# A change to a kernel

A Trainium2 kernel in Tile for eight cores. Each change is traced through the code before it is run; then its result is given, and at the end why.

## The inputs

From the reference program:

~~~python
D_MODEL = 2048
BATCH = 1
SEQ = 1024
DEPTH = 1
DEC_BATCH = 1
DEC_SEQ = 256
PAST_LEN = 128
GRID_W = 64
NA_HEADS = 8
NA_HEAD_DIM = 128
NA_WIDTH = NA_HEADS * NA_HEAD_DIM
NA_WIN_ROWS = 8
NA_WIN_COLS = 16
ML_HEADS = 4
ML_HEAD_DIM = 256
ML_WIDTH = ML_HEADS * ML_HEAD_DIM
ML_CHUNK = 64
ML_CONV_W = 5
MIX_WIDTH = NA_WIDTH + ML_WIDTH
N_GATE_COLS = 2 * 2 * ML_HEADS
PROJ_COLS = 4 * NA_WIDTH + 5 * ML_WIDTH + N_GATE_COLS
RMS_EPS = 1e-6
kernel_name = 'hymba_na2d_mlstm_bidir_encoder'
_drawn_inputs = setup_float32
def setup_float32(seed: int = 0) -> dict:
    key = jax.random.key(0)
    ks = jax.random.split(key, 12)
    nrm = jax.random.normal
    x_prompt = nrm(ks[0], (BATCH, SEQ, D_MODEL), jnp.float32)
    x_sample = nrm(ks[1], (DEC_BATCH, DEC_SEQ, D_MODEL), jnp.float32)
    ln_w = 1.0 + 0.02 * nrm(ks[2], (DEPTH, D_MODEL), jnp.float32)
    w_in = nrm(ks[3], (DEPTH, D_MODEL, PROJ_COLS), jnp.float32) * (D_MODEL ** -0.5)
    na_rpb = 0.1 * nrm(ks[4], (DEPTH, NA_HEADS, 2 * NA_WIN_ROWS - 1, 2 * NA_WIN_COLS - 1), jnp.float32)
    ml_conv_w = nrm(ks[5], (DEPTH, ML_CONV_W, 2 * ML_WIDTH), jnp.float32) * (ML_CONV_W ** -0.5)
    ml_conv_b = 0.02 * nrm(ks[6], (DEPTH, 2 * ML_WIDTH), jnp.float32)
    ig_b = 0.1 * nrm(ks[7], (DEPTH, 2, 1, ML_HEADS), jnp.float32)
    fg_b = jnp.linspace(3.0, 6.0, ML_HEADS, dtype=jnp.float32)[None, None, None, :] + 0.1 * nrm(ks[8], (DEPTH, 2, 1, ML_HEADS), jnp.float32)
    ml_gate_b = jnp.concatenate([ig_b, fg_b], axis=2)
    ml_norm_w = 1.0 + 0.02 * nrm(ks[9], (DEPTH, ML_WIDTH), jnp.float32)
    w_out = nrm(ks[10], (DEPTH, MIX_WIDTH, D_MODEL), jnp.float32) * (MIX_WIDTH ** -0.5)
    final_norm_w = 1.0 + 0.02 * nrm(ks[11], (D_MODEL,), jnp.float32)
    return {'x_prompt': x_prompt, 'x_sample': x_sample, 'ln_w': ln_w, 'w_in': w_in, 'na_rpb': na_rpb,
            'ml_conv_w': ml_conv_w, 'ml_conv_b': ml_conv_b, 'ml_gate_b': ml_gate_b, 'ml_norm_w': ml_norm_w,
            'w_out': w_out, 'final_norm_w': final_norm_w}
def setup_float32(seed=0):
    import zlib
    import numpy as np
    out = dict(_drawn_inputs(seed))
    spreads = {}
    factors = {'ln_w': 6.038, 'na_rpb': 7.48, 'ml_conv_b': 8.0, 'ml_norm_w': 8.0, 'final_norm_w': 2.903}
    for name, (base, spread) in spreads.items():
        noise = np.random.default_rng([zlib.crc32(name.encode()), seed]).standard_normal(out[name].shape)
        drawn = base * np.exp(spread * noise) if base else spread * noise
        out[name] = __import__('jax').numpy.asarray(drawn.astype(out[name].dtype))
    for name, factor in factors.items():
        out[name] = (out[name] * factor).astype(out[name].dtype)
    return out
def setup_inputs():
    return {k: jnp.asarray(v).astype(jnp.bfloat16) for k, v in setup_float32(0).items()}
~~~

## The kernel

This version passes the check below.

~~~python
import math
import concourse.tile as tile
import concourse.bass as bass
from concourse import mybir
from concourse.masks import make_identity
from concourse.libnrt import PhysicalAddress, get_dma_mask_from_physical, logical_to_physical_core_id
from concourse.kernels.custom_comms.operand import DstId, remote_transfer
A = mybir.AluOpType
F = mybir.ActivationFunctionType
AX = mybir.AxisListType
bf = mybir.dt.bfloat16
f32 = mybir.dt.float32
G8 = [list(range(8))]
LN64 = math.log(64.0)
NEG = -1.0e30
TT = 1280
NCH = [(0, 512), (512, 512), (1024, 256)]
POOL = mybir.EngineType.Pool
def engines(src, dst, taken, count):
    free = get_dma_mask_from_physical(src, dst) & ~taken
    mine = [e for e in range(16) if free >> e & 1][:count]
    assert len(mine) == count
    return sum(1 << e for e in mine)
def input_shard_spec():
    return {
        "na_rpb": (None, ("core_a", "core_b", "hbm"), None, None),
        "ml_gate_b": (None, None, None, ("core_a", "core_b")),
        "ml_norm_w": (None, ("core_a", "core_b", "hbm")),
    }
def kernel(tc, ins, outs):
    nc = tc.nc
    xp, xs = ins["x_prompt"], ins["x_sample"]
    hp = tc.high_priority
    V, S, P, Q, T = nc.vector, nc.scalar, nc.gpsimd, nc.sync, nc.tensor
    pid = Q.partition_id()
    pida = S.partition_id()
    pidv = V.partition_id()
    w_in = ins["w_in"][0].rearrange("(k p) c -> p k c", p=128)
    w_out = ins["w_out"][0].rearrange("(k p) c -> p k c", p=128)
    d_rs = nc.dram_tensor("d_rs", [TT], f32)
    d_g2 = nc.dram_tensor("d_g2", [2, TT], f32)
    d_rpb = nc.dram_tensor("d_rpb", [15, 128], bf)
    with tc.sbuf_pool(name="sb", bufs=1) as sb, tc.psum_pool(name="pj", bufs=8) as pj, \
            tc.manual_schedule(engines={mybir.EngineType.PE, mybir.EngineType.SP}):
        def tl(shape, dt, name, tag=None, bufs=None):
            kw = {}
            if tag is not None:
                kw["tag"] = tag
            if bufs is not None:
                kw["bufs"] = bufs
            return sb.tile(shape, dt, name=name, **kw)
        def ps_tile(name):
            return pj.tile([128, 512], f32, name=name, tag="pj")
        def tp_tile(name):
            return pj.tile([128, 512], f32, name=name, tag="pj")[:].bitcast(bf)
        def after(later, earlier):
            tc.add_manual_dep(later.ins, earlier.ins.name, mybir.DependencyInfo(mybir.DependencyClass.NoSync, mybir.DependencyReason.DATA),
                              reason="activation table order")
        xT = tl([128, 16, TT], bf, "xT", tag="xT", bufs=1)
        w1 = tl([128, 16, 384], bf, "w1", tag="w1", bufs=1)
        w3a = tl([128, 16, 272], bf, "w3a", tag="w3", bufs=1)
        w2 = tl([128, 16, 256], bf, "w2", tag="w2", bufs=1)
        lnb = tl([128, 16], bf, "lnb")
        lnw = tl([128, 16], f32, "lnw")
        xo = tl([128, 2, 2048], bf, "xo", tag="big", bufs=1)
        with nc.allow_non_contiguous_dma(reason="small"):
            S.dma_start(out=lnb[:], in_=ins["ln_w"][0].rearrange("(k p) -> p k", p=128))
        V.tensor_copy(out=lnw[:], in_=lnb[:])
        for (k0, k1) in ((0, 1), (1, 2), (2, 4), (4, 6), (6, 8), (8, 10), (10, 13), (13, 16)):
            Q.dma_start_transpose(out=xT[:, k0:k1, 0:1024], in_=xp[0, :, k0 * 128:k1 * 128])
        for k0 in (0, 8):
            Q.dma_start_transpose(out=xT[:, k0:k0 + 8, 1024:1280], in_=xs[0, :, k0 * 128:(k0 + 8) * 128])
        for k in range(16):
            V.tensor_scalar(out=xT[:, k, 0:1024], in0=xT[:, k, 0:1024], scalar1=lnw[:, k:k + 1], scalar2=None, op0=A.mult)
        for k in range(16):
            V.tensor_scalar(out=xT[:, k, 1024:1280], in0=xT[:, k, 1024:1280], scalar1=lnw[:, k:k + 1], scalar2=None, op0=A.mult)
        W1C = (4096, 5120, 0)
        for (k0, k1) in ((0, 2), (2, 6), (6, 11), (11, 16)):
            for i, base in enumerate(W1C):
                S.dma_start(out=w1[:, k0:k1, i * 128:(i + 1) * 128], in_=w_in[:, k0:k1, bass.ds(pida * 128 + base, 128)])
            if k0 == 6:
                for h in range(2):
                    S.dma_start(out=xo[h * 64:(h + 1) * 64, 0, :], in_=xp[0, bass.ds(pida * 64 + h * 512, 64), :])
                S.dma_start(out=xo[0:32, 1, :], in_=xs[0, bass.ds(pida * 32, 32), :])
        Q.dma_start(out=w3a[:, :, 128:256], in_=w_in[:, :, bass.ds(pid * 128 + 6144, 128)])
        with nc.allow_non_contiguous_dma(reason="gate columns"):
            Q.dma_start(out=w3a[:, :, 256:272], in_=w_in[:, :, 9216:9232])
        Q.dma_start(out=w3a[:, :, 0:128], in_=w_in[:, :, bass.ds(pid * 128 + 2048, 128)])
        idb = tl([128, 128], bf, "idb")
        make_identity(nc, idb[:])
        idf = tl([128, 128], f32, "idf")
        make_identity(nc, idf[:])
        nhalf = tl([128, 16], f32, "nhalf")
        P.memset(nhalf[:], -0.5)
        nln = tl([128, 1], f32, "nln")
        P.memset(nln[:], -LN64)
        epst = tl([128, 1], f32, "epst")
        P.memset(epst[:], 1e-6)
        sqt = tl([128, 2 * 1282], bf, "sqt", tag="t5", bufs=2)
        ss = tl([128, 2], f32, "ss")
        P.memset(ss[:], 1.0)
        S.activation(sqt[:, 0:2048], xo[:, 0, :], F.Square, accum_out=ss[:, 0:1])
        S.activation(sqt[0:32, 0:2048], xo[0:32, 1, :], F.Square, accum_out=ss[0:32, 1:2])
        with hp():
            V.tensor_scalar(out=ss[:], in0=ss[:], scalar1=1.0 / 2048, scalar2=1e-6, op0=A.mult, op1=A.add)
        P.tensor_tensor(out=ss[:], in0=ss[:], in1=nhalf[:, 0:2], op=A.pow)
        rg = tl([128, 8, 2], f32, "rg")
        with tc.collective(replica_groups=G8, shared_outs=[rg[:]], sems=1) as cc:
            (s0,) = cc.sems
            n = cc.remote_dma_broadcast_einops(rg[:], ss[:], remote_sem=s0, repeat="R p b -> S p R b")
            cc.wait_inc(s0, n, acquire=[rg[:]])
        cwb = tl([128, 2, 6], bf, "cwb")
        gbb = tl([128, 4], bf, "gbb")
        mnb = tl([128, 1], bf, "mnb")
        rp = tl([15, 128], bf, "rp", tag="kw", bufs=4)
        P.memset(rp[:], 0.0)
        with nc.allow_non_contiguous_dma(reason="small"):
            for i in range(2):
                Q.dma_start(out=cwb[:, i, 0:5], in_=ins["ml_conv_w"][0].rearrange("j f -> f j")[bass.ds(pid * 128 + i * 1024, 128), :])
                Q.dma_start(out=cwb[:, i, 5:6], in_=ins["ml_conv_b"].rearrange("o f -> f o")[bass.ds(pid * 128 + i * 1024, 128), :])
            Q.dma_start(out=gbb[:], in_=ins["ml_gate_b"][:].rearrange("o a b c -> (o a b c)").partition_broadcast(128))
            Q.dma_start(out=mnb[:], in_=ins["ml_norm_w"][:].rearrange("o f -> f o"))
            Q.dma_start(out=rp[:, 48:79], in_=ins["na_rpb"][0, 0])
        cw = tl([128, 2, 6], f32, "cw")
        V.tensor_copy(out=cw[:], in_=cwb[:])
        mnw = tl([128, 1], f32, "mnw")
        V.tensor_copy(out=mnw[:], in_=mnb[:])
        rsb = tl([128, TT], f32, "rsb")
        rs = tl([128, 10], f32, "rs")
        with nc.allow_non_contiguous_dma(reason="small"):
            for h in range(2):
                Q.dma_start(out=d_rs[h * 512:(h + 1) * 512].rearrange("(r t) -> t r", t=64), in_=rg[h * 64:(h + 1) * 64, :, 0])
            Q.dma_start(out=d_rs[1024:1280].rearrange("(r t) -> t r", t=32), in_=rg[0:32, :, 1])
            Q.dma_start(out=rsb[:], in_=d_rs[:].partition_broadcast(128))
            Q.dma_start(out=rs[:], in_=d_rs[:].rearrange("(b p) -> p b", p=128))
        for i, base in enumerate((1024, 3072)):
            Q.dma_start(out=w2[:, :, i * 128:(i + 1) * 128], in_=w_in[:, :, bass.ds(pid * 128 + base, 128)])
        Q.dma_start(out=d_rpb[:], in_=rp[:])
        mrt = tl([128, 1282], f32, "mrt", tag="t5", bufs=2)
        mr = mrt[:, 0:512].bitcast(bf).rearrange("p (s c) -> p s c", c=64)
        P.memset(mr, 0.0)
        toe = bass.AP(d_rpb[:].tensor, 0, [[1, 64], [128, 15], [1, 64]])
        with nc.allow_non_contiguous_dma(reason="toeplitz"):
            Q.dma_start(out=mr[0:64, 0:15, :], in_=toe)
            Q.dma_start(out=mr[64:128, 1:16, :], in_=toe)
        rs2 = tl([128, 10], f32, "rs2")
        V.tensor_scalar(out=rs2[:], in0=rs[:], scalar1=0.5, scalar2=None, op0=A.mult)
        bk = [ps_tile(f"p1_{i}") for i in range(8)]
        p1 = [[bk[2 * i][:, :], bk[2 * i + 1][:, :], bk[6 + i // 2][:, (i % 2) * 256:(i % 2) * 256 + 256]] for i in range(3)]
        for (n0, n1) in ((0, 2), (2, 3)):
            for k in range(16):
                for i in range(3):
                    for n in range(n0, n1):
                        o, l = NCH[n]
                        T.matmul(p1[i][n][:, 0:l], lhsT=w1[:, k, i * 128:(i + 1) * 128], rhs=xT[:, k, o:o + l],
                                 start=(k == 0 and not (i == 1 and n == 2)), stop=(k == 15), skip_group_check=(i < 2 and n == 2))
        rawt = tl([128, 5160], bf, "rawt", tag="call", bufs=1)
        raw = rawt[:, 0:2560].rearrange("p (a t) -> p a t", a=2)
        rawq = rawt[:, 2560:5120].bitcast(f32)
        nq = tl([128, 2, TT], bf, "nq")
        rwn = tl([128, 2, 1286], bf, "rwn", tag="rw", bufs=1)
        P.memset(rwn[:, :, 0:2], 0.0)
        P.memset(rwn[:, :, 1026:1028], 0.0)
        P.memset(rwn[:, :, 1284:1286], 0.0)
        for i in range(2):
            for n, (o, l) in enumerate(NCH):
                po = o + (2 if n < 2 else 4)
                if n == 1:
                    V.tensor_copy(out=raw[:, i, o:o + l], in_=p1[i][n])
                else:
                    S.activation(raw[:, i, o:o + l], p1[i][n], F.Copy)
                V.tensor_tensor(out=rwn[:, i, po:po + l], in0=raw[:, i, o:o + l], in1=rsb[:, o:o + l], op=A.mult)
        for n, (o, l) in enumerate(NCH):
            if n == 1:
                V.tensor_copy(out=rawq[:, o:o + l], in_=p1[2][n])
            else:
                S.activation(rawq[:, o:o + l], p1[2][n], F.Copy)
        vv = tl([128, 10, 258], bf, "vv")
        P.memset(vv[:, :, 256:257], 1.0)
        gt = tl([128, 10, 16], f32, "gt")
        for b in range(10):
            p3 = ps_tile(f"p3_{b}")
            for k in range(16):
                T.matmul(p3[:, 0:272], lhsT=xT[:, k, b * 128:(b + 1) * 128], rhs=w3a[:, k, :], start=(k == 0), stop=(k == 15))
            S.activation(vv[:, b, 0:256], p3[:, 0:256], F.Copy, scale=rs[:, b:b + 1])
            S.activation(gt[:, b, :], p3[:, 256:272], F.Copy, scale=rs[:, b:b + 1])
        w3b = tl([128, 16, 384], bf, "w3b", tag="w1", bufs=1)
        for i, base in enumerate((7168, 8192)):
            Q.dma_start(out=w3b[:, :, i * 128:(i + 1) * 128], in_=w_in[:, :, bass.ds(pid * 128 + base, 128)])
        woa = tl([128, 6, 2048], bf, "woa")
        for k in range(6):
            Q.dma_start(out=woa[:, k, :], in_=w_out[:, k, :])
        ag = tl([128, 2, TT], bf, "ag", tag="wt", bufs=1)
        qk = tl([128, 4, TT], bf, "qk", tag="qk", bufs=1)
        tanhs = []
        def silu2(i, acc):
            th = tl([128, 1282], f32, f"th{i}", tag="t5", bufs=2)
            tanhs.append(S.activation(th[:], acc[:], F.Tanh, scale=0.5))
            V.scalar_tensor_tensor(out=ag[:, i, 0:1024], in0=th[:, 0:1024], scalar=1.0, in1=acc[:, 0:1024], op0=A.add, op1=A.mult)
            V.scalar_tensor_tensor(out=ag[:, i, 1024:1280], in0=th[:, 1026:1282], scalar=1.0, in1=acc[:, 1026:1282], op0=A.add, op1=A.mult)
        def conv_q():
            acc = tl([128, 1282], f32, "acc0", tag="qs0", bufs=1)
            S.activation(acc[:], rwn[:, 0, 0:1282], F.Identity, bias=cw[:, 0, 5:6], scale=cw[:, 0, 0:1])
            for j in range(1, 5):
                V.scalar_tensor_tensor(out=acc[:], in0=rwn[:, 0, j:j + 1282], scalar=cw[:, 0, j:j + 1], in1=acc[:], op0=A.mult, op1=A.add)
            silu2(0, acc)
        def conv_k():
            dg = tl([128, 5, 128], bf, "dg", tag="sx", bufs=2)
            for j in range(5):
                V.tensor_scalar(out=dg[:, j, :], in0=idb[:], scalar1=cw[:, 1, j:j + 1], scalar2=None, op0=A.mult)
            acc = tl([128, 1282], f32, "acc1", tag="qs1", bufs=1)
            for (o, l) in ((0, 428), (428, 428), (856, 426)):
                pcv = ps_tile(f"pcv{o}")
                for j in range(5):
                    T.matmul(pcv[:, 0:l], lhsT=dg[:, j, :], rhs=rwn[:, 1, o + j:o + j + l], start=(j == 0), stop=(j == 4))
                S.activation(acc[:, o:o + l], pcv[:, 0:l], F.Identity, bias=cw[:, 1, 5:6])
            silu2(1, acc)
        conv_q()
        V.scalar_tensor_tensor(out=nq[:, 0, :], in0=rawq, scalar=128.0 ** -0.5, in1=rsb[:], op0=A.mult, op1=A.mult)
        def nak(n):
            o, l = NCH[n]
            p2 = ps_tile(f"p2_{n}")
            for k in range(16):
                T.matmul(p2[:, 0:l], lhsT=w2[:, k, 0:128], rhs=xT[:, k, o:o + l], start=(k == 0), stop=(k == 15))
            V.tensor_tensor(out=nq[:, 1, o:o + l], in0=p2[:, 0:l], in1=rsb[:, o:o + l], op=A.mult)
        sgt = tl([128, TT], bf, "sgt")
        def s4(n):
            o, l = NCH[n]
            p4 = ps_tile(f"p4_{n}")
            for k in range(16):
                T.matmul(p4[:, 0:l], lhsT=w2[:, k, 128:256], rhs=xT[:, k, o:o + l], start=(k == 0), stop=(k == 15))
            gx = tl([128, 1282], f32, f"gx{n}", tag="t5", bufs=2)
            V.tensor_tensor(out=gx[:, 0:l], in0=p4[:, 0:l], in1=rsb[:, o:o + l], op=A.mult)
            tanhs.append(S.activation(gx[:, 512:512 + l], gx[:, 0:l], F.Tanh, scale=0.5))
            V.scalar_tensor_tensor(out=sgt[:, o:o + l], in0=gx[:, 512:512 + l], scalar=1.0, in1=gx[:, 0:l], op0=A.add, op1=A.mult)
        mb = tl([128, 16, 64], bf, "mb")
        flip = tl([128, 128], bf, "flip", tag="mt", bufs=2)
        P.memset(flip[:], 0.0)
        for i in (63, 191):
            P.affine_select(out=flip[:], in_=flip[:], pattern=[[1, 128]], compare_op=A.not_equal, fill=1.0, base=-i, channel_multiplier=1)
        for i in range(2):
            pf = ps_tile(f"pf{i}")
            T.matmul(pf[:], lhsT=flip[:], rhs=mr[:, i * 8:(i + 1) * 8, :].rearrange("p s c -> p (s c)"), start=True, stop=True)
            S.activation(mb[:, i * 8:(i + 1) * 8, :].rearrange("p s c -> p (s c)"), pf[:], F.Copy)
        for h in range(2):
            m = mb[h * 64:(h + 1) * 64]
            P.affine_select(out=m[:, :, 0:48], in_=m[:, :, 0:48], pattern=[[0, 16], [1, 48]], compare_op=A.is_ge, fill=NEG,
                            base=8, channel_multiplier=-1)
            P.affine_select(out=m[:, :, 16:64], in_=m[:, :, 16:64], pattern=[[0, 16], [-1, 48]], compare_op=A.is_ge, fill=NEG,
                            base=7 - 16, channel_multiplier=1)
        mi = tl([128, 9, 64], bf, "mi")
        P.tensor_copy(out=mi[:], in_=mb[:, 3:12, :])
        P.memset(mi[0:64, 8:9, :], NEG)
        P.memset(mi[64:128, 0:1, :], NEG)
        oz = tl([128, 10, 128], bf, "oz")
        def ozb(b):
            p5 = ps_tile(f"p5_{b}")
            for k in range(16):
                T.matmul(p5[:, 0:256], lhsT=xT[:, k, b * 128:(b + 1) * 128], rhs=w3b[:, k, 0:256], start=(k == 0), stop=(k == 15))
            tz = tl([128, 1282], f32, f"tz{b}", tag="t5", bufs=2)
            tanhs.append(S.activation(tz[:, 0:256], p5[:, 0:256], F.Tanh, scale=rs2[:, b:b + 1]))
            V.scalar_tensor_tensor(out=tz[:, 128:256], in0=tz[:, 128:256], scalar=1.0, in1=p5[:, 128:256], op0=A.add, op1=A.mult)
            V.scalar_tensor_tensor(out=oz[:, b, :], in0=tz[:, 0:128], scalar=1.0, in1=tz[:, 128:256], op0=A.add, op1=A.mult)
        callt = tl([128, 5160], bf, "callt", tag="call", bufs=1)
        call = callt[:].rearrange("p (d c r e) -> p d c r e", d=2, c=10, r=2)
        def score(c):
            sl = slice(c * 128, (c + 1) * 128)
            pS = ps_tile(f"pS{c}")
            for r in range(2):
                T.matmul(pS[:, 0:128], lhsT=qkv[:, 1, r, sl], rhs=qkv[:, 0, r, sl], start=(r == 0), stop=(r == 1))
            V.tensor_tensor(out=wt[:, :, sl], in0=pS[:, 0:128].unsqueeze(1).to_broadcast([128, 2, 128]), in1=wt[:, :, sl], op=A.mult)
        orders = [([0, 1, 2, 3, 4, 5, 6, 7], [7, 6, 5, 4, 3, 2, 1, 0]), ([8, 9], [9, 8])]
        steps = [(d, o[st], o[st + 1], st) for seq in orders for st in range(len(seq[0]) - 1) for d, o in enumerate(seq)]
        kws, cfs = {}, {}
        def kwk(i):
            d, c, nx, st = steps[i]
            sl = slice(c * 128, (c + 1) * 128)
            pK = tp_tile(f"pK{i}")
            for r in range(2):
                T.transpose(pK[:, r * 128:(r + 1) * 128], qkv[:, 1, r, sl], idb[:])
            kw = tl([128, 256], bf, f"kw{i}", tag="kw", bufs=4)
            if d == 0:
                V.tensor_scalar(out=kw[:], in0=pK[:, 0:256], scalar1=ka[:, d, c:c + 1], scalar2=None, op0=A.mult)
            else:
                S.activation(kw[:], pK[:, 0:256], F.Copy, scale=ka[:, d, c:c + 1])
            kws[i] = kw
        def upd(i):
            d, c, nx, st = steps[i]
            kw = kws.pop(i)
            pU = ps_tile(f"pU{i}")
            for r in range(2):
                T.matmul(pU[:, r * 129:(r + 1) * 129], lhsT=kw[:, r * 128:(r + 1) * 128], rhs=vv[:, c, 128:257], start=True, stop=True)
            cf = tl([128, 258], f32, f"cf{i}", tag=f"cf{d}", bufs=2)
            if st == 0:
                V.tensor_copy(out=cf[:], in_=pU[:, 0:258])
            else:
                V.scalar_tensor_tensor(out=cf[:], in0=cfs[d][:], scalar=gdec[:, d, c:c + 1], in1=pU[:, 0:258], op0=A.mult, op1=A.add)
            cfs[d] = cf
            S.activation(call[:, d, nx].rearrange("p r e -> p (r e)"), cf[:], F.Copy)
        hsb = tl([128, 10, 128], f32, "hsb", tag="ag", bufs=1)
        hss = tl([128, 10], f32, "hss")
        firsts = [(0, 8), (7, 9)]
        def outc(c):
            sl = slice(c * 128, (c + 1) * 128)
            pN = ps_tile(f"pN{c}")
            for d in range(2):
                o = pN[:, d * 129:(d + 1) * 129]
                inter = c not in firsts[d]
                if inter:
                    for r in range(2):
                        T.matmul(o, lhsT=qs[d][:, r, sl], rhs=call[:, d, c, r, :], start=(r == 0), stop=False)
                T.matmul(o, lhsT=wt[:, d, sl], rhs=vv[:, c, 128:257], start=not inter, stop=True)
            pv = pN[:, 0:258].rearrange("p (d e) -> p d e", d=2)
            dn = tl([128, 2], f32, f"dn{c}", tag="dn", bufs=2)
            S.activation(dn[:], pv[:, :, 128], F.Abs)
            V.tensor_tensor(out=dn[:], in0=dn[:], in1=en[:, :, c], op=A.max)
            V.reciprocal(dn[:], dn[:])
            h0 = tl([128, 128], f32, f"h0{c}", tag="sx", bufs=2)
            S.activation(h0[:], pN[:, 0:128], F.Copy, scale=dn[:, 0:1])
            V.scalar_tensor_tensor(out=hsb[:, c, :], in0=pN[:, 129:257], scalar=dn[:, 1:2], in1=h0[:], op0=A.mult, op1=A.add)
            S.activation(h0[:], hsb[:, c, :], F.Square, accum_out=hss[:, c:c + 1])
        atA = tl([128, 8, 96], bf, "atA")
        atB = tl([128, 8, 64], bf, "atB")
        def na_keys(t):
            if t in (0, 1):
                return 0, 512, 7 - 2 * t
            if t in (6, 7):
                return 512, 512, 15 - 2 * t
            if t < 8:
                return (2 * t - 4) * 64, 576, None
            return 1024, 256, 7 - 2 * (t - 8)
        prs, pts = {}, {}
        def na1(t):
            k0, nk, a = na_keys(t)
            sx = tl([128, 640], f32, f"sx{t}", tag="sx", bufs=2)
            st2 = tl([128, 4], f32, f"st{t}", tag="st", bufs=3)
            halves = [(0, nk)] if nk <= 512 else [(0, 320), (320, 256)]
            for (o, l) in halves:
                pq = ps_tile(f"pq{t}_{o}")
                T.matmul(pq[:, 0:l], lhsT=nq[:, 0, t * 128:(t + 1) * 128], rhs=nq[:, 1, k0 + o:k0 + o + l], start=True, stop=True)
                bias = mi[:, o // 64:(o + l) // 64, :] if a is None else mb[:, a + o // 64:a + (o + l) // 64, :]
                V.tensor_tensor_reduce(out=sx[:, o:o + l], in0=pq[:, 0:l], in1=bias.rearrange("p r c -> p (r c)"), scale=1.0,
                                       scalar=(-3.0e38 if o == 0 else st2[:, 0:1]), op0=A.add, op1=A.max,
                                       accum_out=(st2[:, 0:1] if o == 0 else st2[:, 1:2]))
            V.tensor_scalar(out=st2[:, 2:3], in0=(st2[:, 0:1] if nk <= 512 else st2[:, 1:2]), scalar1=-1.0, scalar2=None, op0=A.mult)
            pr = tl([128, 576], bf, f"pr{t}", tag="pr", bufs=3)
            S.activation(pr[:, 0:nk], sx[:, 0:nk], F.Exp, bias=st2[:, 2:3], accum_out=st2[:, 3:4])
            V.reciprocal(st2[:, 3:4], st2[:, 3:4])
            V.tensor_scalar(out=pr[:, 0:nk], in0=pr[:, 0:nk], scalar1=st2[:, 3:4], scalar2=0.5, op0=A.mult, op1=A.mult)
            prs[t] = pr
        def na2(t):
            k0, nk, a = na_keys(t)
            pr = prs.pop(t)
            nb = (nk + 127) // 128
            ptp = tp_tile(f"ptp{t}")
            pt = tl([128, 5, 128], bf, f"pt{t}", tag="pt", bufs=2)
            for j in range(nb):
                kk = min(128, nk - j * 128)
                T.transpose(ptp[0:kk, j * 128:(j + 1) * 128], pr[:, j * 128:j * 128 + kk], idb[:])
            nf = nk // 128
            S.activation(pt[:, 0:nf, :].rearrange("p j q -> p (j q)"), ptp[:, 0:nf * 128], F.Copy)
            if nb > nf:
                V.tensor_copy(out=pt[0:64, nf, :], in_=ptp[0:64, nf * 128:nb * 128])
            pts[t] = pt
        def na3(t):
            k0, nk, a = na_keys(t)
            pt = pts.pop(t)
            nb = (nk + 127) // 128
            pa = ps_tile(f"pa{t}")
            for j in range(nb):
                kk = min(128, nk - j * 128)
                T.matmul(pa[:, 0:128], lhsT=vv[0:kk, k0 // 128 + j, 0:128], rhs=pt[0:kk, j, :], start=(j == 0), stop=(j == nb - 1))
            sg = sgt[:, t * 128:(t + 1) * 128]
            if t < 4:
                dst, w = atA[:, 2 * t:2 * t + 2, 0:64], 64
            elif t < 8:
                dst, w = atB[:, 2 * t - 8:2 * t - 6, :], 64
            else:
                dst, w = atA[:, 4 * (t - 8):4 * (t - 8) + 4, 64:96], 32
            V.tensor_tensor(out=dst, in0=pa[:, 0:128].rearrange("p (s q) -> p s q", q=w), in1=sg.rearrange("p (s q) -> p s q", q=w), op=A.mult)
        nat = [8, 9, 0, 1, 2, 3, 4, 5, 6, 7]
        oord = [3, 4, 2, 5, 1, 6, 0, 7, 8, 9]
        ones = tl([128, 128], bf, "ones")
        P.memset(ones[:], 1.0)
        rq = tl([128, 10], f32, "rq")
        V.tensor_scalar(out=rq[:], in0=rs[:], scalar1=0.25, scalar2=None, op0=A.mult)
        MEM, last_mem = [], []
        def memc(b):
            if not MEM:
                memb = tl([128, 2564], f32, "memb", tag="big", bufs=1)
                MEM.append(memb[:, 0:1280].bitcast(bf).rearrange("p (s f) -> p s f", s=8))
            mem = MEM[0]
            mt = tl([128, 2, 128], bf, f"mt{b}", tag="mt", bufs=2)
            V.scalar_tensor_tensor(out=mt[:, 0, :], in0=hsb[:, b, :], scalar=rq[:, b:b + 1], in1=oz[:, b, :], op0=A.mult, op1=A.mult)
            P.tensor_scalar(out=mt[:, 1, :], in0=idb[:], scalar1=hss[:, b:b + 1], scalar2=None, op0=A.mult)
            pm = ps_tile(f"pm{b}")
            T.transpose(pm[:].bitcast(bf)[:, 0:128], mt[:, 0, :], idb[:])
            T.matmul(pm[:, 128:256], lhsT=ones[:], rhs=mt[:, 1, :], start=True, stop=True)
            if b < 4:
                s0, n, o, w = 2 * b, 2, 0, 64
            elif b < 8:
                s0, n, o, w = 2 * b - 8, 2, 64, 64
            else:
                s0, n, o, w = 4 * (b - 8), 4, 128, 32
            S.activation(mem[:, s0:s0 + n, o:o + w], pm[:].bitcast(bf)[:, 0:128].rearrange("p (s q) -> p s q", q=w), F.Copy, scale=mnw[:, 0:1])
            last_mem.append(V.tensor_copy(out=mem[:, s0:s0 + n, 160 + o:160 + o + w], in_=pm[:, 128:256].rearrange("p (s q) -> p s q", q=w)))
        GX = {}
        def exchange_att():
            gall = tl([128, 2, 1286], bf, "gall", tag="rw", bufs=1)
            gfl = gall[:].rearrange("p a b -> p (a b)")
            GX["gA"] = gfl[:, 0:768].rearrange("p (s f) -> p s f", s=8)
            GX["gB"] = gfl[:, 768:1280].rearrange("p (s f) -> p s f", s=8)
            GX["gM"] = gfl[:, 1280:2560].rearrange("p (s f) -> p s f", s=8)
            for (dst, src) in ((GX["gA"], atA), (GX["gB"], atB)):
                with tc.collective(replica_groups=G8, shared_outs=[dst], sems=1) as cc:
                    (s0,) = cc.sems
                    n = cc.remote_dma_broadcast_einops(dst, src[:], remote_sem=s0, rearrange="R p S f -> S p R f")
                    cc.wait_inc(s0, n, acquire=[dst])
        W = {}
        def load_wob(n):
            if n == 0:
                wb = tl([128, 4, TT], bf, "wob0", tag="qk", bufs=1)[:].rearrange("p k t -> p (k t)")
            elif n == 1:
                wb = tl([128, 5160], bf, "wob1", tag="call", bufs=1)[:]
            else:
                wb = tl([128, 16, TT], bf, "wob2", tag="xT", bufs=1)[:].rearrange("p k t -> p (k t)")
            W[n] = wb
            for k in range(2):
                one = Q.dma_start(out=wb[:, k * 2048:(k + 1) * 2048], in_=w_out[:, 10 + 2 * n + k, :])
                if n == 2:
                    tc.add_manual_dep(one.ins, last_mem[-1].ins.name, mybir.DependencyInfo(mybir.DependencyClass.Sync, mybir.DependencyReason.DATA),
                                      reason="the exchange goes first")
        def lhs(kt, h):
            if h == 0:
                return (GX["gA"][:, kt, 0:64] if kt < 8 else GX["gM"][:, kt - 8, 0:64])
            if h == 1:
                return (GX["gB"][:, kt, 0:64] if kt < 8 else GX["gM"][:, kt - 8, 64:128])
            return (GX["gA"][:, kt, 64:96] if kt < 8 else GX["gM"][:, kt - 8, 128:160])
        def wcol(kt, o, l):
            if kt < 6:
                return woa[:, kt, o:o + l]
            if kt < 8:
                return woc[:, (kt - 6) * 2048 + o:(kt - 6) * 2048 + o + l]
            if kt < 10:
                return wodv[:, (kt - 8) * 2048 + o:(kt - 8) * 2048 + o + l]
            o += (kt % 2) * 2048
            return W[(kt - 10) // 2][:, o:o + l]
        pOs = {}
        def proj(h, kts, halves=False):
            nn = 1 if h == 2 else 2
            w = 32 if h == 2 else 64
            nj = 128 // w
            if h not in pOs:
                pOs[h] = [ps_tile(f"pO{h}_{i}") for i in range(nn)]
            for i, kt in ([(i, kt) for i in range(nn) for kt in kts] if halves else [(i, kt) for kt in kts for i in range(nn)]):
                if True:
                    for j in range(nj):
                        T.matmul(pOs[h][i][j * w:(j + 1) * w, :], lhsT=lhs(kt, h), rhs=wcol(kt, j * nn * 512 + i * 512, 512),
                                 start=(kt == 0), stop=(kt == 15))
        nak(2)
        with hp():
            gtv = gt[:].rearrange("p b (j m) -> p j m b", m=4)
            gbf = tl([128, 4], f32, "gbf")
            S.activation(gbf[:], gbb[:], F.Copy)
            ngb = tl([128, 4], f32, "ngb")
            S.activation(ngb[:], gbb[:], F.Copy, scale=-1.0)
            ab = tl([128, 2, 10], f32, "ab")
            rl = tl([128, 2, 10], f32, "rl")
            for d in range(2):
                S.activation(ab[:, d, :].unsqueeze(1), gtv[:, 2 * d + 1, bass.ds(pida // 2, 1), :], F.Abs, bias=gbf[:, 2 * d + 1:2 * d + 2])
                S.activation(rl[:, d, :].unsqueeze(1), gtv[:, 2 * d + 1, bass.ds(pida // 2, 1), :], F.Relu, bias=ngb[:, 2 * d + 1:2 * d + 2], scale=-1.0)
            table = S.preload_act_table_set("natural_log_exp_and_others")
            after(table, tanhs[0])
            g1 = S.activation(ab[:], ab[:], F.Exp, scale=-1.0)
            after(g1, table)
            gate_ln = S.activation(ab[:], ab[:], F.Ln, bias=1.0)
            tri = tl([128, 3, 128], f32, "tri", tag="tri", bufs=1)
            P.memset(tri[:], -1.0)
            P.affine_select(out=tri[:, 0, :], in_=tri[:, 0, :], pattern=[[1, 128]], compare_op=A.is_ge, fill=0.0, base=0, channel_multiplier=-1)
            P.affine_select(out=tri[:, 1, :], in_=tri[:, 1, :], pattern=[[-1, 128]], compare_op=A.is_ge, fill=0.0, base=0, channel_multiplier=1)
            pg = ps_tile("pg")
            for d in range(2):
                for i, x in enumerate((rl, ab)):
                    T.matmul(pg[:, d * 10:(d + 1) * 10], lhsT=tri[:, d, :], rhs=x[:, d, :], start=(i == 0), stop=(i == 1))
            for i, x in enumerate((rl, ab)):
                T.matmul(pg[:, 20:40], lhsT=tri[:, 2, :], rhs=x[:].rearrange("p d b -> p (d b)"), start=(i == 0), stop=(i == 1))
            zr = tl([128, 1], f32, "zr")
            P.memset(zr[:], 0.0)
            fa = tl([128, 2, 2, 10], f32, "fa")
            V.tensor_copy(out=fa[:].rearrange("p k d b -> p (k d b)"), in_=pg[:, 0:40])
            pre = tl([128, 2, 10], f32, "pre")
            P.memset(pre[:], 0.0)
            tot = fa[:, 1]
            V.tensor_tensor_scan(out=pre[:, 0, 1:8], data0=tot[:, 0, 0:7], data1=zr[:].to_broadcast([128, 7]), initial=0.0, op0=A.add, op1=A.add)
            V.tensor_tensor_scan(out=pre[:, 1, 0:7][:, ::-1], data0=tot[:, 1, 1:8][:, ::-1], data1=zr[:].to_broadcast([128, 7]), initial=0.0,
                                 op0=A.add, op1=A.add)
            V.tensor_copy(out=pre[:, 0, 9:10], in_=tot[:, 0, 8:9])
            V.tensor_copy(out=pre[:, 1, 8:9], in_=tot[:, 1, 9:10])
            fc = tl([128, 2, 10], f32, "fc")
            V.tensor_tensor(out=fc[:], in0=fa[:, 0], in1=pre[:], op=A.add)
            ut = tl([128, 2, 32], f32, "ut")
            P.memset(ut[:], 0.0)
            for d in range(2):
                V.scalar_tensor_tensor(out=ut[:, d, 0:10].unsqueeze(1), in0=gtv[:, 2 * d, bass.ds(pidv // 2, 1), :], scalar=gbf[:, 2 * d:2 * d + 1],
                                       in1=fc[:, d, :].unsqueeze(1), op0=A.add, op1=A.subtract)
            u = ut[:, :, 0:10]
        nak(0)
        with hp():
            pu = ps_tile("pu")
            T.transpose(pu[0:64, 0:128], ut[:].rearrange("p d b -> p (d b)"), idf[:])
            mx = tl([64, 128], f32, "mx")
            P.memset(mx[:], 0.0)
            V.tensor_tensor_scan(out=mx[0:10, :], data0=pu[0:10, 0:128], data1=zr[0:10, :].to_broadcast([10, 128]), initial=0.0, op0=A.max, op1=A.max)
            V.tensor_tensor_scan(out=mx[32:42, :][:, ::-1], data0=pu[32:42, 0:128][:, ::-1], data1=zr[32:42, :].to_broadcast([10, 128]), initial=0.0,
                                 op0=A.max, op1=A.max)
        conv_k()
        with hp():
            bcol = tl([64, 1], f32, "bcol")
            V.tensor_copy(out=bcol[0:32, :], in_=mx[0:32, 127:128])
            V.tensor_copy(out=bcol[32:64, :], in_=mx[32:64, 0:1])
            pb = ps_tile("pb")
            T.transpose(pb[0:1, 0:64], bcol[:], idf[0:64, 0:64])
            crow = tl([1, 64], f32, "crow", tag="kw", bufs=4)
            P.memset(crow[:], 0.0)
            V.tensor_tensor_scan(out=crow[:, 1:8], data0=pb[0:1, 0:7], data1=zr[0:1, :].to_broadcast([1, 7]), initial=0.0, op0=A.max, op1=A.max)
            V.tensor_tensor_scan(out=crow[:, 32:39][:, ::-1], data0=pb[0:1, 33:40][:, ::-1], data1=zr[0:1, :].to_broadcast([1, 7]), initial=0.0,
                                 op0=A.max, op1=A.max)
            V.tensor_copy(out=crow[:, 9:10], in_=pb[0:1, 8:9])
            V.tensor_copy(out=crow[:, 40:41], in_=pb[0:1, 41:42])
        s4(2)
        with hp():
            pc = ps_tile("pc")
            T.transpose(pc[0:64, 0:1], crow[:], idf[0:1, 0:1])
            ccol_ = tl([64, 1], f32, "ccol_")
            V.tensor_copy(out=ccol_[:], in_=pc[0:64, 0:1])
            V.tensor_scalar(out=mx[:], in0=mx[:], scalar1=ccol_[:, 0:1], scalar2=-1.0, op0=A.max, op1=A.mult)
            for d in range(2):
                Q.dma_start(out=d_g2[d].rearrange("(b t) -> b t", t=128), in_=mx[32 * d:32 * d + 10, :])
            nm = tl([128, 2, TT], f32, "nm", tag="big", bufs=1)
            Q.dma_start(out=nm[:], in_=d_g2[:].partition_broadcast(128))
        nak(1)
        with tc.collective(replica_groups=G8, shared_outs=[qk[:]], sems=3) as cc:
            passed = cc.remote_sem_update_broadcast(cc.sems[2]).ins
            for i in range(2):
                for arm in tc.SwitchCoreId([POOL], n=128):
                    me = arm.pa.phys
                    taken, moves = 0, []
                    for to in (me & ~1, me | 1):
                        mask = engines(me, to, taken, 8)
                        taken |= mask
                        pa = PhysicalAddress.from_phys(to)
                        moves.append(remote_transfer(dst_ids=[DstId(rid=pa.rid, pnc=pa.pnc)], dma_engine_mask=mask, remote_sem=cc.sems[i].sem,
                                                     src=ag[:, i, :], dst=qk[:, 2 * (arm.logical % 2) + i, :]))
                    cc.remote_dma_fused(moves)
                cc.wait_inc(cc.sems[i], 16, acquire=[qk[:, i:4:2, :]])
            cc.wait_inc(cc.sems[2], passed.remote_sem_inc(), acquire=[qk[:]])
        na1(8)
        s4(0)
        na1(9)
        pum = ps_tile("pum")
        T.transpose(pum[:, 0:64], mx[:], idf[0:64, 0:64])
        wod = tl([128, 16, 256], bf, "wod", tag="w2", bufs=1)
        wodv = wod[:].rearrange("p a b -> p (a b)")
        for k in range(2):
            Q.dma_start(out=wodv[:, k * 2048:(k + 1) * 2048], in_=w_out[:, 8 + k, :])
        woc = tl([128, 4352], bf, "woc", tag="w3", bufs=1)
        for k in range(2):
            Q.dma_start(out=woc[:, k * 2048:(k + 1) * 2048], in_=w_out[:, 6 + k, :])
        na1(0)
        s4(1)
        na2(8)
        na1(1)
        ozb(oord[0])
        na2(9)
        na3(8)
        na1(2)
        nmv = nm[:].rearrange("p d (b t) -> p d b t", t=128)
        en = tl([128, 2, 10], f32, "en")
        V.tensor_tensor(out=en[:], in0=pum[:, 0:64].rearrange("p (d b) -> p d b", d=2)[:, :, 0:10], in1=fc[:], op=A.subtract)
        S.activation(en[:], en[:], F.Exp)
        rr = tl([128, 2, 10], f32, "rr")
        rn = tl([128, 2, 10], f32, "rn")
        P.memset(rr[:], 0.0)
        V.tensor_copy(out=rn[:, 0, :], in_=nmv[:, 0, :, 127])
        V.tensor_copy(out=rn[:, 1, :], in_=nmv[:, 1, :, 0])
        V.tensor_copy(out=rr[:, 0, 1:8], in_=rn[:, 0, 0:7])
        V.tensor_copy(out=rr[:, 0, 9:10], in_=rn[:, 0, 8:9])
        V.tensor_copy(out=rr[:, 1, 0:7], in_=rn[:, 1, 1:8])
        V.tensor_copy(out=rr[:, 1, 8:9], in_=rn[:, 1, 9:10])
        gdec = tl([128, 2, 10], f32, "gdec")
        V.tensor_tensor(out=gdec[:], in0=rn[:], in1=rr[:], op=A.subtract)
        S.activation(gdec[:], gdec[:], F.Exp)
        ka = tl([128, 2, 10], f32, "ka")
        V.tensor_tensor(out=ka[:], in0=u, in1=rn[:], op=A.add)
        S.activation(ka[:], ka[:], F.Exp)
        rb = tl([128, 2, 10], f32, "rb")
        V.tensor_scalar(out=rb[:], in0=rr[:], scalar1=-1.0, scalar2=-LN64, op0=A.mult, op1=A.add)
        ub = tl([128, 2, 10], f32, "ub")
        V.tensor_scalar(out=ub[:], in0=u, scalar1=-LN64, scalar2=None, op0=A.add)
        wt = tl([128, 2, TT], bf, "wt", tag="wt", bufs=1)
        wm = [tl([128, 1282], f32, f"wm{d}", tag=f"qs{d}", bufs=1) for d in range(2)]
        for d in (1, 0):
            sg = 1 if d == 0 else -1
            wmv = wm[d][:, 0:TT].rearrange("p (b t) -> p b t", t=128)
            P.affine_select(out=wmv, in_=nmv[:, d], pattern=[[0, 10], [sg, 128]], compare_op=A.is_ge, fill=NEG, base=0, channel_multiplier=-sg)
        for b in oord:
            S.activation(wt[:, 0, b * 128:(b + 1) * 128], wm[0][:, b * 128:(b + 1) * 128], F.Exp, bias=ub[:, 0, b:b + 1])
        P.tensor_tensor(out=wm[1][:, 0:TT].rearrange("p (b t) -> p b t", t=128), in0=wm[1][:, 0:TT].rearrange("p (b t) -> p b t", t=128),
                        in1=ub[:, 1, :].unsqueeze(2).to_broadcast([128, 10, 128]), op=A.add)
        S.activation(wt[:, 1, :], wm[1][:, 0:TT], F.Exp)
        qkv = qk[:].rearrange("p (r a) t -> p a r t", a=2)
        qst, qs = [], []
        def scale_q():
            e = tl([128, 2, 1286], bf, "e", tag="rw", bufs=1)
            for d in range(2):
                qst.append(tl([128, 2, 1282], bf, f"qs{d}", tag=f"qs{d}", bufs=1))
                qs.append(qst[d][:, :, 0:TT])
                P.memset(qst[d][:, :, TT:1282], 0.0)
                P.tensor_tensor(out=nmv[:, d], in0=nmv[:, d], in1=rb[:, d, :].unsqueeze(2).to_broadcast([128, 10, 128]), op=A.add)
                S.activation(e[:, d, 0:TT], nm[:, d, :], F.Exp)
                V.tensor_tensor(out=qs[d], in0=qkv[:, 0], in1=e[:, d, 0:TT].unsqueeze(1).to_broadcast([128, 2, TT]), op=A.mult)
        na2(0)
        na3(9)
        sets = [(2 * k, 2 * k + 1) for k in range(8)]
        for i in range(9):
            for k in sets[2 * i - 1:2 * i] if 1 <= i < 5 else ():
                for x in k:
                    upd(x)
            if i < 4:
                for x in sets[2 * i]:
                    kwk(x)
            if i < 8:
                ozb(oord[i + 1])
            if i == 7:
                ozb(oord[9])
            if i < 5:
                na1(nat[i + 5])
            if i < 5:
                na2(nat[i + 3])
            if i == 5:
                na2(nat[8])
                na2(nat[9])
            if i < 6:
                na3(nat[i + 2])
            if i == 6:
                na3(nat[8])
                na3(nat[9])
                exchange_att()
            if i < 5:
                score(oord[2 * i])
                score(oord[2 * i + 1])
            if i == 0:
                scale_q()
            if i < 4:
                for x in sets[2 * i + 1]:
                    kwk(x)
                for x in sets[2 * i]:
                    upd(x)
            if i == 5:
                load_wob(0)
                xr = tl([128, 2560], bf, "xr", tag="rsb", bufs=1)
                for j in range(2):
                    for h in range(2):
                        Q.dma_start(out=xr[j * 64:(j + 1) * 64, h * 1024:(h + 1) * 1024], in_=xp[0, bass.ds(pid * 64 + h * 512, 64), j * 1024:(j + 1) * 1024])
                for j in range(4):
                    Q.dma_start(out=xr[j * 32:(j + 1) * 32, 2048:2560], in_=xs[0, bass.ds(pid * 32, 32), j * 512:(j + 1) * 512])
            if 2 <= i < 7:
                outc(oord[2 * (i - 2)])
                outc(oord[2 * (i - 2) + 1])
            if i == 7:
                load_wob(1)
                proj(2, range(8))
            if 4 <= i < 9:
                memc(oord[2 * (i - 4)])
                memc(oord[2 * (i - 4) + 1])
        fw = tl([128, 2 * TT], bf, "fw", tag="wt", bufs=1)
        fnw = ins["final_norm_w"]
        for j in range(2):
            Q.dma_start(out=fw[j * 64:(j + 1) * 64, 0:1024], in_=fnw[j * 1024:(j + 1) * 1024].partition_broadcast(64))
        for j in range(4):
            Q.dma_start(out=fw[j * 32:(j + 1) * 32, 1024:1536], in_=fnw[j * 512:(j + 1) * 512].partition_broadcast(32))
        gm = tl([128, 8, 320], bf, "gm", tag="nq", bufs=1)
        with tc.collective(replica_groups=G8, shared_outs=[gm[:]], sems=1) as cc:
            (s0,) = cc.sems
            n = cc.remote_dma_broadcast_einops(gm[:], MEM[0], remote_sem=s0, rearrange="R p S f -> S p R f")
            load_wob(2)
            for h in (0, 1):
                proj(h, range(8))
            cc.wait_inc(s0, n, acquire=[gm[:]])
        hr = tl([128, 4, 160], f32, "hr", tag="t5", bufs=2)
        table = S.preload_act_table_set("natural_log_exp_and_others")
        after(table, tanhs[-1])
        gm4 = gm[:].rearrange("p (m r) f -> p m r f", r=2)
        gmn = GX["gM"].rearrange("p (m r) f -> p m r f", r=2)
        for (o, w) in ((128, 32), (0, 64), (64, 64)):
            q = hr[:, :, o:o + w]
            V.tensor_tensor(out=q, in0=gm4[:, :, 0, 160 + o:160 + o + w], in1=gm4[:, :, 1, 160 + o:160 + o + w], op=A.add)
            after(S.activation(q, q, F.Ln, bias=epst[:, 0:1], scale=1.0 / 256), table)
            S.activation(q, q, F.Exp, scale=-0.5)
            V.tensor_tensor(out=gmn[:, :, :, o:o + w], in0=gm4[:, :, :, o:o + w], in1=q.unsqueeze(2).to_broadcast([128, 4, 2, w]), op=A.mult)
        y = tl([128, 2564], f32, "y", tag="big", bufs=1)
        yn = tl([128, 2560], bf, "yn", tag="ag", bufs=1)
        selx = tl([128, 3, 128], f32, "selx", tag="tri", bufs=1)
        sel2, sel4 = selx[:, 0, :], selx[:, 1, :]
        V.tensor_tensor(out=selx[:, 0, 0:64], in0=idf[:, 0:64], in1=idf[:, 64:128], op=A.add)
        V.tensor_copy(out=selx[:, 0, 64:128], in_=selx[:, 0, 0:64])
        V.tensor_tensor(out=selx[:, 1, 0:32], in0=selx[:, 0, 0:32], in1=selx[:, 0, 32:64], op=A.add)
        for i in range(1, 4):
            V.tensor_copy(out=selx[:, 1, i * 32:(i + 1) * 32], in_=selx[:, 1, 0:32])
        ysq = tl([128, 1282], f32, "ysq", tag="t5", bufs=2)
        WID = {0: 64, 1: 64, 2: 32}
        sys_ = {}
        def resid(h):
            nn = 1 if h == 2 else 2
            yo = h * 1024
            pO = pOs[h]
            sy = tl([128, 4], f32, f"sy{h}", tag="sy", bufs=3)
            sys_[h] = sy
            for i in range(nn):
                a = yo + i * 512
                V.tensor_tensor(out=y[:, a:a + 512], in0=pO[i][:], in1=xr[:, a:a + 512], op=A.add)
                S.activation(ysq[:, i * 512:i * 512 + 512], y[:, a:a + 512], F.Square, accum_out=sy[:, i:i + 1])
        def finish(h):
            nn = 1 if h == 2 else 2
            w = WID[h]
            nj = 128 // w
            yo = h * 1024
            width = nn * 512
            sy = sys_[h]
            pr2 = ps_tile(f"pr2{h}")
            for i in range(nn):
                T.matmul(pr2[:, 0:1], lhsT=(sel4 if h == 2 else sel2), rhs=sy[:, i:i + 1], start=(i == 0), stop=(i == nn - 1))
            S.activation(sy[:, 2:3], pr2[:, 0:1], F.Ln, bias=epst[:, 0:1], scale=1.0 / 2048)
            S.activation(sy[:, 3:4], sy[:, 2:3], F.Exp, scale=-0.5)
            for i in range(nn):
                a = yo + i * 512
                fo = 1024 if h == 2 else i * 512
                V.scalar_tensor_tensor(out=yn[:, a:a + 512], in0=y[:, a:a + 512], scalar=sy[:, 3:4], in1=fw[:, fo:fo + 512], op0=A.mult, op1=A.mult)
            for (p, c, l, go, hh) in pieces:
                if hh != h:
                    continue
                for arm in tc.SwitchCoreId([POOL]):
                    rank = arm.logical % 8
                    to = logical_to_physical_core_id(arm.logical - rank, arm.node_id_4, trn_type="TRN2")
                    pa = PhysicalAddress.from_phys(to)
                    cg.remote_dma(go[:, rank, :], yn[:, c:c + l], remote_sem=cg.sems[p], pid=pa.pnc, routing_id=pa.rid,
                                  dma_engine_mask=engines(arm.pa.phys, to, 0, 8))
                    if rank == 0:
                        cg.wait_inc(cg.sems[p], 64, acquire=[go])
        def store(h):
            w = WID[h]
            width = 512 if h == 2 else 1024
            for (p, c, l, go, hh) in pieces:
                if hh != h:
                    continue
                for j in range(128 // w):
                    c0 = j * width + c - h * 1024
                    if h == 2:
                        dst = outs[1][0, :, c0:c0 + l].rearrange("(R t) f -> t R f", t=32)
                    else:
                        dst = outs[0][0, h * 512:(h + 1) * 512, c0:c0 + l].rearrange("(R t) f -> t R f", t=64)
                    Q.dma_start(out=dst, in_=go[j * w:(j + 1) * w, :, :])
        def g512(t):
            return t.rearrange("p (r f) -> p r f", r=8)
        def qh(d):
            return g512(qst[d][:].rearrange("p r t -> p (r t)")[:, 0:2048])
        woaf = woa[:].rearrange("p k c -> p (k c)")
        pieces = [
            (0, 0, 512, g512(woaf[:, 0:4096]), 0),
            (1, 512, 512, g512(woaf[:, 4096:8192]), 0),
            (2, 2048, 512, g512(woaf[:, 8192:12288]), 2),
            (3, 1024, 512, g512(woc[:, 0:4096]), 1),
            (4, 1536, 256, qh(0), 1),
            (5, 1792, 256, qh(1), 1),
        ]
        with tc.collective(replica_groups=G8, shared_outs=[go for (_, _, _, go, _) in pieces], sems=6) as cg:
            proj(2, range(8, 16))
            resid(2)
            proj(0, range(8, 12))
            finish(2)
            proj(0, range(12, 16))
            resid(0)
            proj(1, range(8, 12))
            finish(0)
            proj(1, range(12, 16), halves=True)
            resid(1)
            finish(1)
            for arm in tc.Switch({mybir.EngineType.SP: pid}, 8):
                if arm == 0:
                    for h in (2, 0, 1):
                        store(h)
~~~

## The check

Each version is built for the chip and then run in the instruction-level simulator with its race detector on. The run must end, and the outputs must be finite and agree with the reference within bounds. A version can fail by a data race, a semaphore race, a deadlock, NaN or inf, wrong values, a read of memory that it has not written, or a refusal by the build. The simulator fills memory that was never written with NaN and refuses most reads of bytes that still belong to an earlier tile. Tile gives a tile its slot at its first write; tiles of one tag take their slots in the order in which the code first writes them, while other ready work may be reordered; a deadlock over slots is found when the kernel is built.

## Change 1, to the kernel above

~~~diff
--- before.py
+++ after.py
@@ -296,7 +296,7 @@
             else:
                 V.scalar_tensor_tensor(out=cf[:], in0=cfs[d][:], scalar=gdec[:, d, c:c + 1], in1=pU[:, 0:258], op0=A.mult, op1=A.add)
             cfs[d] = cf
-            S.activation(call[:, d, nx].rearrange("p r e -> p (r e)"), cf[:], F.Copy)
+            P.tensor_copy(out=call[:, d, nx].rearrange("p r e -> p (r e)"), in_=cf[:])
         hsb = tl([128, 10, 128], f32, "hsb", tag="ag", bufs=1)
         hss = tl([128, 10], f32, "hss")
         firsts = [(0, 8), (7, 9)]
@@ -392,7 +392,7 @@
             mem = MEM[0]
             mt = tl([128, 2, 128], bf, f"mt{b}", tag="mt", bufs=2)
             V.scalar_tensor_tensor(out=mt[:, 0, :], in0=hsb[:, b, :], scalar=rq[:, b:b + 1], in1=oz[:, b, :], op0=A.mult, op1=A.mult)
-            P.tensor_scalar(out=mt[:, 1, :], in0=idb[:], scalar1=hss[:, b:b + 1], scalar2=None, op0=A.mult)
+            (P if b in oord[:6] else V).tensor_scalar(out=mt[:, 1, :], in0=idb[:], scalar1=hss[:, b:b + 1], scalar2=None, op0=A.mult)
             pm = ps_tile(f"pm{b}")
             T.transpose(pm[:].bitcast(bf)[:, 0:128], mt[:, 0, :], idb[:])
             T.matmul(pm[:, 128:256], lhsT=ones[:], rhs=mt[:, 1, :], start=True, stop=True)
@@ -603,11 +603,10 @@
             sg = 1 if d == 0 else -1
             wmv = wm[d][:, 0:TT].rearrange("p (b t) -> p b t", t=128)
             P.affine_select(out=wmv, in_=nmv[:, d], pattern=[[0, 10], [sg, 128]], compare_op=A.is_ge, fill=NEG, base=0, channel_multiplier=-sg)
-        for b in oord:
-            S.activation(wt[:, 0, b * 128:(b + 1) * 128], wm[0][:, b * 128:(b + 1) * 128], F.Exp, bias=ub[:, 0, b:b + 1])
-        P.tensor_tensor(out=wm[1][:, 0:TT].rearrange("p (b t) -> p b t", t=128), in0=wm[1][:, 0:TT].rearrange("p (b t) -> p b t", t=128),
-                        in1=ub[:, 1, :].unsqueeze(2).to_broadcast([128, 10, 128]), op=A.add)
-        S.activation(wt[:, 1, :], wm[1][:, 0:TT], F.Exp)
+        for d, eng in ((1, P), (0, V)):
+            wmv = wm[d][:, 0:TT].rearrange("p (b t) -> p b t", t=128)
+            eng.tensor_tensor(out=wmv, in0=wmv, in1=ub[:, d, :].unsqueeze(2).to_broadcast([128, 10, 128]), op=A.add)
+            S.activation(wt[:, d, :], wm[d][:, 0:TT], F.Exp)
         qkv = qk[:].rearrange("p (r a) t -> p a r t", a=2)
         qst, qs = [], []
         def scale_q():
@@ -684,8 +683,7 @@
             (s0,) = cc.sems
             n = cc.remote_dma_broadcast_einops(gm[:], MEM[0], remote_sem=s0, rearrange="R p S f -> S p R f")
             load_wob(2)
-            for h in (0, 1):
-                proj(h, range(8))
+            proj(0, range(8))
             cc.wait_inc(s0, n, acquire=[gm[:]])
         hr = tl([128, 4, 160], f32, "hr", tag="t5", bufs=2)
         table = S.preload_act_table_set("natural_log_exp_and_others")
@@ -764,12 +762,11 @@
             return t.rearrange("p (r f) -> p r f", r=8)
         def qh(d):
             return g512(qst[d][:].rearrange("p r t -> p (r t)")[:, 0:2048])
-        woaf = woa[:].rearrange("p k c -> p (k c)")
         pieces = [
-            (0, 0, 512, g512(woaf[:, 0:4096]), 0),
-            (1, 512, 512, g512(woaf[:, 4096:8192]), 0),
-            (2, 2048, 512, g512(woaf[:, 8192:12288]), 2),
-            (3, 1024, 512, g512(woc[:, 0:4096]), 1),
+            (0, 0, 512, g512(W[2][:, 4096:8192]), 0),
+            (1, 512, 512, g512(W[2][:, 8192:12288]), 0),
+            (2, 2048, 512, g512(W[2][:, 12288:16384]), 2),
+            (3, 1024, 512, g512(W[2][:, 16384:20480]), 1),
             (4, 1536, 256, qh(0), 1),
             (5, 1792, 256, qh(1), 1),
         ]
@@ -780,9 +777,9 @@
             finish(2)
             proj(0, range(12, 16))
             resid(0)
-            proj(1, range(8, 12))
+            proj(1, range(4))
             finish(0)
-            proj(1, range(12, 16), halves=True)
+            proj(1, range(4, 16), halves=True)
             resid(1)
             finish(1)
             for arm in tc.Switch({mybir.EngineType.SP: pid}, 8):
~~~

### Trace

1. Hunks in order.
 - `upd`: the copy of `cf` into `call[:, d, nx]` goes from ScalarE to GpSimd (tags `cf0`/`cf1`, bufs=2; tag `call`).
 - `memc`: `mt[:, 1, :]` is written by GpSimd for `oord[:6]` and by VectorE for the last four blocks (tag `mt`, bufs=2).
 - Decay weights: ten biased Exp calls for d=0 become one add of `ub[:, 0]` in place in `wm[0]` on VectorE and one Exp; d=1 keeps GpSimd.
 - `gm` collective: only `proj(0, range(8))` stays inside.
 - `pieces`: the four 512-column landing buffers go from `woa`/`woc` to `W[2][:, 4096:20480]`, tag `xT`.
 - Tail: `proj(1, range(8, 12))` becomes `proj(1, range(4))`, and the halves call covers `range(4, 16)`.

2. `P.tensor_copy(out=call[:, d, nx]..., in_=cf[:])`. Is it legal on GpSimd? The Trainium skill's PSUM page bars that engine from PSUM only; `cf` is `tl([128, 258], f32, ...)` and `callt` is bf16, both in SBUF. Width: call is 2*10*2*129 = 5160 columns, and one (d, c) block is 258, equal to cf. First trip i=0: d=0, c=0, nx=1, st=0; V copies pU into cf, then P copies. Step i=1 does d=1, c=7, nx=6. The third cf of d=0 needs the first slot free: its readers are the P copy and the next step's V update, both earlier work. The last pair of steps is k=7, (14, 15): `orders[1]`, d=0 from 8 to 9 and d=1 from 9 to 8. The reader `lhsT=qs[d]..., rhs=call[:, d, c, r, :]` skips `firsts`, so it reads only blocks that some nx named. No P-to-P read across cores' partitions occurs, since the producer is V. It closes.

3. Can P's queue hold these copies behind a remote wait that needs them? `upd` ends in the loop trip i=4 (`sets[2 * i - 1:2 * i]` for i<5), while `exchange_att()` comes at i=6. The ag exchange precedes all of them and takes only `ag`. No cycle.

4. `(P if b in oord[:6] else V).tensor_scalar(...)`. Blocks 3,4,2,5,1,6 go to P, and 0,7,8,9 to V. Trips: i=4 gives 3,4; i=5 gives 2,5; i=6 gives 1,6; i=7 gives 0,7; i=8 gives 8,9. Operands: `idb` bf16, `hss[:, b:b+1]` a [128,1] fp32 scalar written by the Square's `accum_out` in `outc(b)`, traced at i=2..6, before memc(b). Output is bf16 in SBUF, paired with bf16 `ones` in the matmul. Both halves of mt are written before the transpose and the matmul. At i=6 the P calls follow exchange_att in text, and that exchange waits on `atA`/`atB`, which need no memc result on any core. It closes.

5. Decay weights. Before, wt[:,0] = Exp(wm0 + ub0) per block of 128; now wm0 is first added to `ub[:, 0, :].unsqueeze(2).to_broadcast([128, 10, 128])`, block b receiving ub[:,0,b]. That is the same sum, fp32. Masked entries are -1e30 plus a small number, and Exp gives 0. `wmv` is [128,10,128] over 0:1280 of 1282, all written by the affine_select (which handles d=1, then d=0). The V add has input and output at the same addresses element for element, and both SBUF inputs start at partition 0, so the Trainium skill's VectorE hang condition on different quadrants does not arise.

6. Who still reads wm[0] when its slot is reused? `qst[0]` has tag `qs0`, bufs=1, first written in `scale_q` by V or by the P memset; the release of wm[0] depends on the V add and the single Exp, neither of which needs qst. `score` multiplies wt in place after both Exp calls. wt's own predecessor `ag` has the same readers as before. It closes.

7. Landing buffers. `wob2` is [128,16,1280], 20480 columns flat. The slices are 4096:8192, 8192:12288, 12288:16384 and 16384:20480: each 4096 = 8*512, and the last ends exactly at 20480. `load_wob(2)` writes k=0 at 0:2048 and k=1 at 2048:4096. `wcol` for kt=14,15 reads offsets below 4096: (kt%2)*2048 + 1536 + 512 = 4096 at most. So the landing zone is disjoint from the weights that are still read inside `cg`. `W[2]` is set before `pieces` is built.

8. Can a peer's write land while core 0 still reads xT there? The last xT readers are `ozb(oord[8])` and `ozb(oord[9])` at i=7. The tile wob2 gets its slot only after xT is released, and its first write additionally waits on `last_mem[-1]`, the V copy of memc(9), after all ozb results were consumed (`oz[:, b, :]` feeds every memc). Does a sender also come late enough? `finish(2)` on any core needs `proj(2, range(8, 16))`, which reads `gM`; that is written from `gm4` after `cc.wait_inc(s0, n, acquire=[gm[:]])`. gm holds core 0's MEM, and MEM is sent only after core 0's ten memc calls. memc(b)'s transpose follows V's use of p5 of block b, and PE matmuls complete in program order by the Trainium skill's TensorE page. So every read of xT on core 0 precedes any peer's yn write through this data path, whatever the form of the ready signals.

9. Are unwritten landing bytes read? The store reads `go[j*w:(j+1)*w, :, :]` on core 0 only. Eight ranks each write `go[:, rank, :]`, all 128 partitions by l columns, and `cg.wait_inc(cg.sems[p], 64, acquire=[go])` covers 8 senders times 8 engines. `engines(..., 0, 8)` is unchanged, so 64 stands. Pieces 4 and 5 are untouched. The other cores never read that zone.

10. Are woa and woc safe to read late? They are no longer in `shared_outs`, so nothing overwrites them; `proj(1, range(4))` reads woa, and the halves call reads woa kt 4,5, woc 6,7, wodv 8,9 and W[0..2]. No later tile takes tags `w3`, `w2`, `qk`, `call` or `xT`. `gB` is read until the end, and gall's tag `rw` has no later tile.

11. Accumulation for h=1: `start=(kt == 0)` falls in `proj(1, range(4))`, `stop` at kt=15 in the halves call; per i the trips are 0..3, then 4..15, sixteen in all. j=0,1 put w=64 rows on partitions 0-63 and 64-127, so one j's first_mm clears only its own quadrants. The other work between them, `finish(0)`'s pr2, is a separate PSUM tile and hence a separate bank.

12. PSUM slots. First writes from i=7 on: pO2_0, pm0, pm7, pm8, pm9, pO0_0, pO0_1, pr22, pO1_0, pO1_1, pr20, pr21. With eight slots, pO1_0 needs at most the slot of pO2_0 or an older one; pO2 is freed by resid(2), which waits for nothing after it. pr22 and pr20 are freed by the Ln. Inside `cg` no more than pO2, pO0 x2, pO1 x2 and three pr2 are alive: eight. PE in manual order meets no cycle.

13. The wait order in the gm collective: `proj(0, range(8))` reads gA, gB, woa and woc, none depending on gm. Removing proj(1) from it removes no wait.

14. Weighing: no fault was found. The riskiest access is the remote write into `W[2][:, 4096:20480]`, former xT bytes. It is closed by the acquisition of gm, which carries core 0's finished MEM, and by the 4096 bound on the weight reads. What remains unseen is the builder's treatment of sharing part of a tile whose other columns are in use; `gall`, with gA and gB shared separately and gM written locally, already uses parts of one tile in that way. The forecast is a pass.

Verdict before the run: it passes the check (chance of passing: 85 in 100).

### Result

The version passed the check.

## Why change 1 passed

A near version failed with a data race:

~~~text
concourse.bass_interp.WorkerRaceCondition: Worker process crashed during simulation: 1 (exit code 1)
Worker 1 raised bass_rust.RaceCondition: Multi-core race on woa_607: prior op issued by core 0, current op issued by core 7 (detected on core 0)
WRITE(woa_607) without proper synchronization with prior op READ(woa_607) which is core 0 PE instruction #1937, but this WRITE is only synchronized with core 0 PE instructions through #1792.
[cut]
~~~

From that version to this one:

~~~diff
--- before.py
+++ after.py
@@ -763,10 +763,9 @@
         def qh(d):
             return g512(qst[d][:].rearrange("p r t -> p (r t)")[:, 0:2048])
-        woaf = woa[:].rearrange("p k c -> p (k c)")
         pieces = [
-            (0, 0, 512, g512(woaf[:, 0:4096]), 0),
-            (1, 512, 512, g512(woaf[:, 4096:8192]), 0),
-            (2, 2048, 512, g512(woaf[:, 8192:12288]), 2),
-            (3, 1024, 512, g512(woc[:, 0:4096]), 1),
+            (0, 0, 512, g512(W[2][:, 4096:8192]), 0),
+            (1, 512, 512, g512(W[2][:, 8192:12288]), 0),
+            (2, 2048, 512, g512(W[2][:, 12288:16384]), 2),
+            (3, 1024, 512, g512(W[2][:, 16384:20480]), 1),
             (4, 1536, 256, qh(0), 1),
             (5, 1792, 256, qh(1), 1),
~~~

The change leaves the matmuls of `proj(1, ...)` over the first eight weight tiles until late. `proj(1, range(4))` and `proj(1, range(4, 16), halves=True)` now run inside the `cg` collective, so core 0's PE reads `woa` and `woc` there. The kernel before the change landed peers' results in those two tiles and was protected because every read of them, by `proj(2, range(8))` and by `for h in (0, 1): proj(h, range(8))`, came before `cg` opened.

The near version kept `woaf[:, ...]` as landing space. Its message says core 7's write into `woa_607` was ordered only after core 0's PE instructions through #1792, while #1937 still read it. The reads of `woa` inside `cg` are those of `proj(1, ...)`, and the only remote writes into it are the sends of `finish`. The message does not say which of pieces 0 to 2 met the read.

The version here lands in `W[2][:, 4096:20480]`. The old `xT` reads end with `ozb` at i=7. Later weight reads stop at column 4096: `(kt % 2) * 2048` plus at most 2048. A peer's send needs `gm`, which carries core 0's finished `MEM`.

The deciding rule comes from the code and message: a landing buffer's owner must have finished its reads before peers may write.

On a chip. No chip run of this version is shown, and a pass in the simulator leaves that open.

The trace in hindsight. The forecast was right. Step 10 decided it: `woa` and `woc` are read inside `cg`, so they must not be landing space; steps 7 and 8 cleared the new one. Two side steps are false. Step 12: "First writes from i=7 on: pO2_0" omits `p5_8` and `p5_9`, which `ozb` writes first; with them `pO1_0` still needs at most the slot of `pO2_0`, eight tiles back. Step 13: "reads gA, gB, woa and woc" is wrong, since `lhs(kt, 0)` takes only `GX["gA"]` for kt below 8. Step 14's doubt about sharing part of a tile is settled for this case by the pass.

To carry over. When reads of a buffer are moved later, past the opening of a collective that lists it in `shared_outs`, check that peers' writes into it are still ordered after the last such read; if not, one cure, taken here, is to let the landing columns lie where the owner's reads have already ended.
